# Trunk stage: which weight slots are split from fp32 and which are read back from the kept fp16 copy, and the numbering of the split pipeline

A Trainium2 kernel in raw Bass, reviewed for correctness before it was run.

## The reference

~~~python
import math
import jax, jax.numpy as jnp
from jax import lax
import numpy as np
D_MODEL = 1024
BATCH = 1
SEQ = 2048
DEPTH = 1
DEC_BATCH = 8
DEC_SEQ = 4
PAST_LEN = 8192
PAGE_SIZE = 128
HEAD_DIM = 64
MIX_WIDTH = D_MODEL
ATTN_SCALE = HEAD_DIM ** -0.5
H_A = MIX_WIDTH // 4 // HEAD_DIM
HKV_A = H_A // 2
WIN_A = 128
H_C = MIX_WIDTH // 4 // HEAD_DIM
HKV_C = H_C
C_BRANCHES = ((128, 1), (512, 4), (2048, 16))
WIN_C_MAX = 2048
D_INNER_B = MIX_WIDTH // 2
SSM_HEAD_DIM = 64
H_B = D_INNER_B // SSM_HEAD_DIM
SSM_GROUPS = 2
D_STATE = 128
CONV_K = 4
CONV_DIM = D_INNER_B + 2 * SSM_GROUPS * D_STATE
SSD_CHUNK = 128
D_FF = 4 * D_MODEL
NUM_BUCKETS = 32
REL_MAX_DIST = 2048
BLOCK = 128
EPS = 1e-6
IN_SPLITS = (H_A * HEAD_DIM, HKV_A * HEAD_DIM, HKV_A * HEAD_DIM,
             H_C * HEAD_DIM, HKV_C * HEAD_DIM, HKV_C * HEAD_DIM,
             D_INNER_B, CONV_DIM, H_B)
IN_COLS = sum(IN_SPLITS)
kernel_name = "hymba_swa_ssd_dilated_decoder_step"
def rms_normalize(x):
    xf = x.astype(jnp.float32)
    return xf * lax.rsqrt(jnp.mean(xf * xf, axis=-1, keepdims=True) + EPS)
def rmsnorm(x, g):
    return (rms_normalize(x) * g.astype(jnp.float32)).astype(x.dtype)
def t5_bucket(dist):
    max_exact = NUM_BUCKETS // 2
    d = jnp.maximum(dist, 0)
    df = jnp.maximum(d, 1).astype(jnp.float32)
    large = max_exact + (jnp.log(df / max_exact) / math.log(REL_MAX_DIST / max_exact)
                         * (NUM_BUCKETS - max_exact)).astype(jnp.int32)
    return jnp.where(d < max_exact, d, jnp.minimum(large, NUM_BUCKETS - 1))
def rel_bias(dist, table):
    return jnp.moveaxis(table[t5_bucket(dist)].astype(jnp.float32), -1, 0)
def softmax_with_sink(logits, valid, sink):
    masked = jnp.where(valid, logits, -jnp.inf)
    m = jnp.max(masked, axis=-1, keepdims=True)
    if sink is not None:
        m = jnp.maximum(m, sink)
    p = jnp.exp(masked - m)
    den = jnp.sum(p, axis=-1, keepdims=True)
    if sink is not None:
        den = den + jnp.exp(sink - m)
    return p / den, (m + jnp.log(den))[..., 0]
def banded_attention(q, k, v, window, dil, table, sink):
    assert window <= BLOCK
    n, L, H, dh = q.shape
    hkv = k.shape[2]
    g = H // hkv
    nb = -(-L // BLOCK)
    lp = nb * BLOCK
    padw = ((0, 0), (0, lp - L), (0, 0), (0, 0))
    qb = jnp.pad(q, padw).astype(jnp.float32).reshape(n, nb, BLOCK, hkv, g, dh)
    def with_prev(x):
        xb = jnp.pad(x, padw).astype(jnp.float32).reshape(n, nb, BLOCK, hkv, dh)
        prev = jnp.pad(xb, ((0, 0), (1, 0), (0, 0), (0, 0), (0, 0)))[:, :nb]
        return jnp.concatenate([prev, xb], axis=2)
    kb = with_prev(k)
    vb = with_prev(v)
    qi = jnp.arange(BLOCK)[:, None]
    kj = jnp.arange(2 * BLOCK)[None, :]
    dist = BLOCK + qi - kj
    kpos = jnp.arange(nb)[:, None, None] * BLOCK - BLOCK + kj
    valid = (dist >= 0) & (dist <= window) & (kpos >= 0)
    bias = rel_bias(dist * dil, table).reshape(hkv, g, BLOCK, 2 * BLOCK)
    logits = jnp.einsum('nbqhgd,nbshd->nbhgqs', qb, kb) + bias
    sk = None if sink is None else sink.astype(jnp.float32).reshape(hkv, g, 1, 1)
    probs, lse = softmax_with_sink(logits, valid[None, :, None, None], sk)
    out = jnp.einsum('nbhgqs,nbshd->nbqhgd', probs, vb).reshape(n, lp, H, dh)[:, :L]
    lse = lse.transpose(0, 1, 4, 2, 3).reshape(n, lp, H)[:, :L]
    return out, lse
def dilated_banded_attention(q, k, v, window, dil, table):
    n, L = q.shape[:2]
    def to_res(x):
        return x.reshape(n, L // dil, dil, *x.shape[2:]).swapaxes(1, 2).reshape(n * dil, L // dil, *x.shape[2:])
    def from_res(x):
        return x.reshape(n, dil, L // dil, *x.shape[2:]).swapaxes(1, 2).reshape(n, L, *x.shape[2:])
    out, lse = banded_attention(to_res(q), to_res(k), to_res(v), window // dil, dil, table, None)
    return from_res(out), from_res(lse)
def gathered_window_attention(q, kbuf, vbuf, knew, vnew, window, dil, table, sink):
    n, T, H, dh = q.shape
    hkv = knew.shape[2]
    g = H // hkv
    kc = jnp.concatenate([kbuf, knew.astype(kbuf.dtype)], axis=1)
    vc = jnp.concatenate([vbuf, vnew.astype(vbuf.dtype)], axis=1)
    lbuf = kbuf.shape[1]
    steps = jnp.arange(window // dil + 1)
    idx = lbuf + jnp.arange(T)[:, None] - steps[None, :] * dil
    valid = idx >= 0
    idx = jnp.maximum(idx, 0)
    kg = kc[:, idx].astype(jnp.float32)
    vg = vc[:, idx].astype(jnp.float32)
    qg = q.astype(jnp.float32).reshape(n, T, hkv, g, dh)
    bias = rel_bias(steps * dil, table).reshape(hkv, g, -1)
    logits = jnp.einsum('nthgd,ntshd->nthgs', qg, kg) + bias
    sk = None if sink is None else sink.astype(jnp.float32).reshape(hkv, g, 1)
    probs, lse = softmax_with_sink(logits, valid[None, :, None, None, :], sk)
    out = jnp.einsum('nthgs,ntshd->nthgd', probs, vg).reshape(n, T, H, dh)
    return out, lse.reshape(n, T, H)
def causal_dwconv(xbc, prev, w, b):
    xpad = jnp.concatenate([prev.astype(xbc.dtype), xbc], axis=1)
    y = lax.conv_general_dilated(xpad, w[:, None, :].astype(xbc.dtype), (1,), 'VALID',
                                 dimension_numbers=('NWC', 'WIO', 'NWC'),
                                 feature_group_count=CONV_DIM)
    return y + b.astype(xbc.dtype), xpad[:, -(CONV_K - 1):]
def ssd_chunked(x, dt, A, Bm, Cm, h0):
    n, L, H, P = x.shape
    f32 = jnp.float32
    rep = H // Bm.shape[2]
    Bh = jnp.repeat(Bm.astype(f32), rep, axis=2)
    Ch = jnp.repeat(Cm.astype(f32), rep, axis=2)
    Q = min(SSD_CHUNK, L)
    nc = -(-L // Q)
    pad = nc * Q - L
    def chunks(t):
        t = jnp.pad(t, ((0, 0), (0, pad)) + ((0, 0),) * (t.ndim - 2))
        return t.reshape(n, nc, Q, *t.shape[2:])
    xc = chunks(x.astype(f32) * dt[..., None])
    ac = chunks(dt * A)
    Bc = chunks(Bh)
    Cc = chunks(Ch)
    acum = jnp.cumsum(ac, axis=2)
    causal = jnp.tril(jnp.ones((Q, Q), dtype=bool))
    seg = acum[:, :, :, None, :] - acum[:, :, None, :, :]
    decay = jnp.exp(jnp.where(causal[None, None, :, :, None], seg, -jnp.inf))
    scores = jnp.einsum('nclhd,ncshd->nclsh', Cc, Bc) * decay
    y_diag = jnp.einsum('nclsh,ncshp->nclhp', scores, xc)
    to_end = jnp.exp(acum[:, :, -1:, :] - acum)
    states = jnp.einsum('nclhd,nclhp->nchpd', Bc * to_end[..., None], xc)
    chunk_decay = jnp.exp(acum[:, :, -1, :])
    def step(h, inp):
        dec, st = inp
        return h * dec[..., None, None] + st, h
    h_last, h_prev = lax.scan(step, h0.astype(f32),
                              (chunk_decay.swapaxes(0, 1), states.swapaxes(0, 1)))
    h_prev = h_prev.swapaxes(0, 1)
    y_off = jnp.einsum('nclhd,nchpd->nclhp', Cc * jnp.exp(acum)[..., None], h_prev)
    y = (y_diag + y_off).reshape(n, nc * Q, H, P)[:, :L]
    return y, h_last
def hybrid_layer(h, W, l, past):
    n, L, _ = h.shape
    f32 = jnp.float32
    u = rmsnorm(h, W['norm_mix_g'][l])
    proj = u @ W['w_in'][l]
    offs = []
    acc = 0
    for s in IN_SPLITS[:-1]:
        acc += s
        offs.append(acc)
    qa, ka, va, qc, kc, vc, z, xbc, dt_raw = jnp.split(proj, offs, axis=-1)
    tab_a = W['rel_bias'][:, :H_A]
    tab_c = W['rel_bias'][:, H_A:]
    qa = rmsnorm(qa.reshape(n, L, H_A, HEAD_DIM), W['a_q_norm_g'][l]) * ATTN_SCALE
    ka = rmsnorm(ka.reshape(n, L, HKV_A, HEAD_DIM), W['a_k_norm_g'][l])
    va = va.reshape(n, L, HKV_A, HEAD_DIM)
    if past is None:
        oa, _ = banded_attention(qa, ka, va, WIN_A, 1, tab_a, W['a_sinks'][l])
    else:
        oa, _ = gathered_window_attention(qa, past[0], past[1], ka, va, WIN_A, 1, tab_a, W['a_sinks'][l])
    qc = rmsnorm(qc.reshape(n, L, H_C, HEAD_DIM), W['c_q_norm_g'][l]) * ATTN_SCALE
    kc = rmsnorm(kc.reshape(n, L, HKV_C, HEAD_DIM), W['c_k_norm_g'][l])
    vc = vc.reshape(n, L, HKV_C, HEAD_DIM)
    outs, lses = [], []
    for window, dil in C_BRANCHES:
        if past is None:
            o, s = dilated_banded_attention(qc, kc, vc, window, dil, tab_c)
        else:
            o, s = gathered_window_attention(qc, past[2], past[3], kc, vc, window, dil, tab_c, None)
        outs.append(o)
        lses.append(s)
    wts = jax.nn.softmax(jnp.stack(lses, axis=-1), axis=-1)
    oc = jnp.einsum('nlhbd,nlhb->nlhd', jnp.stack(outs, axis=-2), wts)
    conv_prev = jnp.zeros((n, CONV_K - 1, CONV_DIM), h.dtype) if past is None else past[5]
    h0 = jnp.zeros((n, H_B, SSM_HEAD_DIM, D_STATE), f32) if past is None else past[4]
    xbc_c, conv_new = causal_dwconv(xbc, conv_prev, W['conv_w'][l], W['conv_b'][l])
    xbc_c = jax.nn.silu(xbc_c)
    xs, bm, cm = jnp.split(xbc_c, [D_INNER_B, D_INNER_B + SSM_GROUPS * D_STATE], axis=-1)
    xs = xs.reshape(n, L, H_B, SSM_HEAD_DIM)
    dt = jax.nn.softplus(dt_raw.astype(f32) + W['dt_bias'][l].astype(f32))
    A = -jnp.exp(W['a_log'][l].astype(f32))
    y, h_last = ssd_chunked(xs, dt, A, bm.reshape(n, L, SSM_GROUPS, D_STATE),
                            cm.reshape(n, L, SSM_GROUPS, D_STATE), h0)
    y = y + W['d_skip'][l].astype(f32)[:, None] * xs.astype(f32)
    gated = (y.reshape(n, L, D_INNER_B) * jax.nn.silu(z.astype(f32))).reshape(n, L, SSM_GROUPS, -1)
    ob = (rms_normalize(gated).reshape(n, L, D_INNER_B) * W['ssm_norm_g'][l].astype(f32)).astype(h.dtype)
    mixed = jnp.concatenate([oa.reshape(n, L, -1).astype(h.dtype), ob,
                             oc.reshape(n, L, -1).astype(h.dtype)], axis=-1)
    h = h + mixed @ W['w_out'][l]
    u2 = rmsnorm(h, W['norm_mlp_g'][l])
    h = h + jnp.square(jax.nn.relu(u2 @ W['w_up'][l])) @ W['w_down'][l]
    if past is None:
        la = min(WIN_A, L)
        lc = min(WIN_C_MAX, L)
        st = (ka[:, L - la:], va[:, L - la:], kc[:, L - lc:], vc[:, L - lc:],
              h_last.astype(h.dtype), conv_new)
    else:
        st = (ka, va, kc, vc, h_last.astype(h.dtype), conv_new)
    return h, st
def run_trunk(x, W, past):
    h = x
    per_layer = []
    for l in range(DEPTH):
        past_l = None if past is None else tuple(c[l] for c in past)
        h, st = hybrid_layer(h, W, l, past_l)
        per_layer.append(st)
    stacked = tuple(jnp.stack([st[i] for st in per_layer]) for i in range(6))
    return h, stacked
def setup_inputs(seed: int = 0) -> dict:
    key = jax.random.key(seed)
    ks = jax.random.split(key, 32)
    f32 = jnp.float32
    def nrm(k, shape, scale):
        return jax.random.normal(k, shape, f32) * scale
    def gain(k, shape):
        return 1.0 + 0.05 * jax.random.normal(k, shape, f32)
    la = min(WIN_A, PAST_LEN)
    lc = min(WIN_C_MAX, PAST_LEN)
    dt0 = jnp.exp(jax.random.uniform(ks[20], (DEPTH, H_B), f32, math.log(1e-3), math.log(1e-1)))
    dt_bias = dt0 + jnp.log(-jnp.expm1(-dt0))
    a_log = jnp.log(jax.random.uniform(ks[21], (DEPTH, H_B), f32, 1.0, 16.0))
    return {
        'x_prompt': nrm(ks[0], (BATCH, SEQ, D_MODEL), 1.0),
        'x_sample': nrm(ks[1], (DEC_BATCH, DEC_SEQ, D_MODEL), 1.0),
        'cache_a_k': nrm(ks[2], (DEPTH, DEC_BATCH, la, HKV_A, HEAD_DIM), 1.0),
        'cache_a_v': nrm(ks[3], (DEPTH, DEC_BATCH, la, HKV_A, HEAD_DIM), 1.0),
        'cache_c_k': nrm(ks[4], (DEPTH, DEC_BATCH, lc, HKV_C, HEAD_DIM), 1.0),
        'cache_c_v': nrm(ks[5], (DEPTH, DEC_BATCH, lc, HKV_C, HEAD_DIM), 1.0),
        'state_ssm': nrm(ks[6], (DEPTH, DEC_BATCH, H_B, SSM_HEAD_DIM, D_STATE), 0.1),
        'state_conv': nrm(ks[7], (DEPTH, DEC_BATCH, CONV_K - 1, CONV_DIM), 1.0),
        'norm_mix_g': gain(ks[8], (DEPTH, D_MODEL)),
        'w_in': nrm(ks[9], (DEPTH, D_MODEL, IN_COLS), D_MODEL ** -0.5),
        'a_q_norm_g': gain(ks[10], (DEPTH, HEAD_DIM)),
        'a_k_norm_g': gain(ks[11], (DEPTH, HEAD_DIM)),
        'a_sinks': nrm(ks[12], (DEPTH, H_A), 0.5),
        'c_q_norm_g': gain(ks[13], (DEPTH, HEAD_DIM)),
        'c_k_norm_g': gain(ks[14], (DEPTH, HEAD_DIM)),
        'rel_bias': nrm(ks[15], (NUM_BUCKETS, H_A + H_C), 0.5),
        'conv_w': nrm(ks[16], (DEPTH, CONV_K, CONV_DIM), CONV_K ** -0.5),
        'conv_b': nrm(ks[17], (DEPTH, CONV_DIM), 0.02),
        'dt_bias': dt_bias,
        'a_log': a_log,
        'd_skip': gain(ks[18], (DEPTH, H_B)),
        'ssm_norm_g': gain(ks[19], (DEPTH, D_INNER_B)),
        'w_out': nrm(ks[22], (DEPTH, MIX_WIDTH, D_MODEL), 0.5 * MIX_WIDTH ** -0.5),
        'norm_mlp_g': gain(ks[23], (DEPTH, D_MODEL)),
        'w_up': nrm(ks[24], (DEPTH, D_MODEL, D_FF), D_MODEL ** -0.5),
        'w_down': nrm(ks[25], (DEPTH, D_FF, D_MODEL), 0.5 * D_FF ** -0.5),
    }
def reference(x_prompt, x_sample, cache_a_k, cache_a_v, cache_c_k, cache_c_v, state_ssm, state_conv,
              norm_mix_g, w_in, a_q_norm_g, a_k_norm_g, a_sinks, c_q_norm_g, c_k_norm_g, rel_bias,
              conv_w, conv_b, dt_bias, a_log, d_skip, ssm_norm_g, w_out, norm_mlp_g, w_up, w_down):
    W = {
        'norm_mix_g': norm_mix_g, 'w_in': w_in,
        'a_q_norm_g': a_q_norm_g, 'a_k_norm_g': a_k_norm_g, 'a_sinks': a_sinks,
        'c_q_norm_g': c_q_norm_g, 'c_k_norm_g': c_k_norm_g, 'rel_bias': rel_bias,
        'conv_w': conv_w, 'conv_b': conv_b, 'dt_bias': dt_bias, 'a_log': a_log,
        'd_skip': d_skip, 'ssm_norm_g': ssm_norm_g, 'w_out': w_out,
        'norm_mlp_g': norm_mlp_g, 'w_up': w_up, 'w_down': w_down,
    }
    y_prompt, st_p = run_trunk(x_prompt, W, None)
    past = (cache_a_k, cache_a_v, cache_c_k, cache_c_v, state_ssm, state_conv)
    y_sample, st_s = run_trunk(x_sample, W, past)
    p_a_k, p_a_v, p_c_k, p_c_v, p_ssm, p_conv = st_p
    s_a_k, s_a_v, s_c_k, s_c_v, s_ssm, s_conv = st_s
    return (y_prompt, y_sample, p_a_k, p_a_v, p_c_k, p_c_v, p_ssm, p_conv,
            s_a_k, s_a_v, s_c_k, s_c_v, s_ssm, s_conv)
_drawn_inputs = setup_inputs
def setup_inputs(seed=0):
    import zlib
    import numpy as np
    out = dict(_drawn_inputs(seed))
    spreads = {}
    factors = {'a_q_norm_g': 23.749,
     'a_sinks': 200.0,
     'c_q_norm_g': 25.134,
     'rel_bias': 2.843,
     'd_skip': 5.497,
     'ssm_norm_g': 3.305,
     'norm_mlp_g': 2.758}
    for name, (base, spread) in spreads.items():
        noise = np.random.default_rng([zlib.crc32(name.encode()), seed]).standard_normal(out[name].shape)
        drawn = base * np.exp(spread * noise) if base else spread * noise
        out[name] = __import__('jax').numpy.asarray(drawn.astype(out[name].dtype))
    for name, factor in factors.items():
        out[name] = (out[name] * factor).astype(out[name].dtype)
    return out
~~~

## The kernel before

This version produced NaN or inf:

~~~text
NonfiniteError: scratch_kept_w has 262144 nan elements, 100%
~~~

Parts that the change does not touch are left out, as marked.

~~~python
from contextlib import ExitStack
import math
import numpy as np
import concourse.bass as bass
from concourse import mybir
from concourse.alu_op_type import AluOpType as ALU
ACT = mybir.ActivationFunctionType
AX = mybir.AxisListType
F32 = mybir.dt.float32
F16 = mybir.dt.float16
BF16 = mybir.dt.bfloat16
P = 128
D = 1024
KT = D // P
SEQ, DEC_N, DEC_T = 2048, 8, 4
NS = DEC_N * DEC_T
TOK = SEQ + NS
NT = SEQ // P
HD = 64
STATE = 128
HB = 8
COLS = 2824
QKV = 1280
ZX = 1536
TC = QKV + HB
FF = 4096
WS = 64.0
HS = 4.0
EPS = 1e-6
NEG = -1e30
DILS = (1, 4, 16)
WIN = 128
LINE = 384
OROW = 264
class Alloc:
# ... lines 36 to 40 left out
    def sb(self, name, shape, dt=F32):
        return self.ctx.enter_context(self.nc.sbuf_tensor(f"{self.stage}_{name}", shape, dt))
    def ps(self, name, shape, dt=F32):
        return self.ctx.enter_context(self.nc.psum_tensor(f"{self.stage}_{name}", shape, dt))
    def sem(self, name):
        self.own.append(self.nc.alloc_semaphore(f"{self.stage}_{name}"))
# ... lines 47 to 57 left out
    def release(self):
        for s in self.own:
            self.nc.release_semaphore(s)
# ... lines 61 to 64 left out
def project(nc, io, before):
    with ExitStack() as ctx:
# ... lines 67 to 106 left out
        tok_out = [nc.alloc_semaphore(f"proj_tok_out{i}") for i in range(2)]
        conv_out = a.sem("conv_out")
        N_CONST = 8
# ... lines 110 to 118 left out
        with nc.Block() as block:
            @block.sync
            def _(sp):
# ... lines 122 to 139 left out
                for i in range(2 * KT):
                    if i >= 2:
                        sp.wait_ge(w_hi_done, i - 1)
                        sp.wait_ge(w_lo_done, i - 1)
                    sp.dma_start(w_raw[:, i % 2, :], w_src[:, i // 2, (i % 2) * half:(i % 2 + 1) * half]).then_inc(w_in[i % 2], 16)
                sp.dma_start(raw_s[:, :, :, 0:3].rearrange("p k n t -> p (k n) t"), io["state_conv"].rearrange("p k n t -> p (k n) t")).then_inc(conv_out, 16)
                blocks(sp, body)
# ... lines 147 to 173 left out
            def _(act):
                act.wait_ge(eps_set, 1)
                act.wait_ge(const_in, 16 * N_CONST)
                def head_rms_of(n, j, nt):
                    t = 4 * n + j
                    act.wait_ge(head_sum, t + 1)
                    act.activation(hrr[0:nt, j % 2, :], hss[0:nt, j % 2, :], ACT.Ln, bias=eps[0:nt, :], scale=1.0 / HD).then_inc(head_log, 1)
                    act.wait_ge(head_log, t + 1)
                    act.activation(hrr[0:nt, j % 2, :], hrr[0:nt, j % 2, :], ACT.Exp, scale=-0.5).then_inc(head_rms, 1)
                def rms(n, tiles, nt):
                    for j in range(tiles):
# ... lines 185 to 190 left out
                    act.wait_ge(squared, 4 * n + tiles)
                    act.activation(ss[0:nt, 0:tiles], ss[0:nt, 0:tiles], ACT.Ln, bias=eps[0:nt, :], scale=1.0 / D).then_inc(logged, 1)
                    act.wait_ge(logged, n + 1)
                    act.activation(rr[0:nt, 0:tiles], ss[0:nt, 0:tiles], ACT.Exp, scale=-0.5).then_inc(rms_ready, 1)
                def store(n, s, w):
                    act.wait_ge(col_ready, 12 * n + s + 1)
# ... lines 197 to 199 left out
                def body(n, tiles, nt, prompt):
# ... lines 201 to 203 left out
                    for k in range(KT):
                        act.wait_ge(turned_done, KT * n + k + 1)
                        act.activation(u_hi[:, k, 0:w], turned[k % 2][:, 0:w], ACT.Copy, scale=g_mix[:, k:k + 1]).then_inc(hi_done, 1)
                    def silu_of(c):
                        act.wait_ge(conv_done, KT * n + c + 1)
# ... lines 209 to 213 left out
                    for c in range(12):
                        act.wait_ge(col_done, 12 * n + c + 1)
                        if c < 4:
                            if known_at_least(n, 1):
                                act.wait_ge(col_out[c % 4], 16 * 3 * n)
                            act.activation(col[:, c, 0:w], colp[c % 2][:, 0:w], ACT.Silu, scale=1.0 / WS).then_inc(col_ready, 1)
                            if c >= 1:
                                store(n, c - 1, w)
                            continue
                        k = c - 4
                        if prompt:
                            if known_at_least(n, 1):
                                act.wait_ge(conv_done, KT * (n - 1) + k + 1)
                            act.activation(raw[:, k, 3:3 + w], colp[c % 2][:, 0:w], ACT.Copy, scale=1.0 / WS).then_inc(col_taken, 1)
                        else:
                            act.activation(raw_s[:, k, :, 3:7], colp[c % 2][:, 0:w].rearrange("p (n t) -> p n t", t=DEC_T),
                                           ACT.Copy, scale=1.0 / WS).then_inc(col_taken, 1)
                        if k >= 2:
                            silu_of(k - 2)
# ... lines 233 to 235 left out
                    for j in range(tiles):
                        for q in range(3):
# ... lines 238 to 242 left out
                            act.activation(tok[0:nt, j % 2, q * 512:q * 512 + qw], tokp[(3 * j + q) % 4][0:nt, 0:qw],
                                           ACT.Copy, scale=1.0 / WS).then_inc(tok_taken, 1)
                        if j >= 1:
                            head_rms_of(n, j - 1, nt)
                    head_rms_of(n, tiles - 1, nt)
                rms(0, 4, P)
                for i in range(2 * KT):
                    act.wait_ge(w_in[i % 2], 16 * (i // 2 + 1))
                    act.activation(w_hi[:, i // 2, (i % 2) * half:(i % 2 + 1) * half], w_raw[:, i % 2, :], ACT.Copy, scale=WS).then_inc(w_hi_done, 1)
                blocks(act, body)
                for s in range(4):
                    act.wait_ge(col_out[s], 16 * 3 * (NT // 4 + 1))
            @block.vector
            def _(dve):
# ... lines 257 to 319 left out
                for i in range(2 * KT):
                    dve.wait_ge(w_hi_done, i + 1)
                    c = slice((i % 2) * half, (i % 2 + 1) * half)
                    dve.scalar_tensor_tensor(w_lo[:, i // 2, c], w_raw[:, i % 2, :], WS, w_hi[:, i // 2, c], ALU.mult, ALU.subtract).then_inc(w_lo_done, 1)
                blocks(dve, body)
            @block.tensor
# ... lines 326 to 371 left out
def scan(nc, io, before):
    with ExitStack() as ctx:
        a = Alloc(nc, ctx, "scan", before)
        NC = NT + 1
        A_, NACUM, DT, DT_END, DECAY = range(5)
# ... lines 377 to 429 left out
        N_CONST = 9
# ... lines 431 to 446 left out
        with nc.Block() as block:
# ... lines 448 to 499 left out
            def _(act):
# ... lines 501 to 503 left out
                act.wait_ge(dt_step, 3)
                act.activation(dt_e[:, :, :], dt_e[:, :, :], ACT.Exp, scale=-1.0).then_inc(dt_act, 1)
                act.wait_ge(dt_step, 4)
                act.activation(dt_l[:, :, :], dt_y[:, :, :], ACT.Ln).then_inc(dt_act, 1)
# ... lines 508 to 512 left out
                def first(c, u, nt):
                    if past(c):
                        act.wait_ge(h_done, c - 1)
                    act.wait_ge(b_turned, c + 1)
                    act.activation(b_tok[0:nt, u, :, :], psB[0:nt, :, :], ACT.Copy).then_inc(b_ready, 1)
                    if past(c):
                        act.wait_ge(c_ready, c - 1)
# ... lines 520 to 530 left out
                def third(c, u, nt):
                    act.wait_ge(g_done, c + 1)
                    if past(c):
                        act.wait_ge(m_ready, c - 1)
                    act.activation(rs[:, u, :, 0:nt], psG[:, 0:2, 0:nt], ACT.Ln, bias=eps[:, :], scale=1.0 / 256).then_inc(g_log, 1)
                    act.wait_ge(g_log, c + 1)
                    act.activation(rs[:, u, :, 0:nt], rs[:, u, :, 0:nt], ACT.Exp, scale=-0.5).then_inc(rs_ready, 1)
                    act.wait_ge(m_ready, c + 1)
                    if past(c):
                        act.wait_ge(mix_out[u], 32 * (c // 2) if isinstance(c, int) else 16 * (c - u))
                    act.activation(m_hi[:, u, :, 0:nt], m[:, u, :, 0:nt], ACT.Copy).then_inc(hi_ready, 1)
                chunks(act, first, second, third)
            @block.vector
# ... lines 544 to 759 left out
def attend(nc, io, before):
    with ExitStack() as ctx:
        a = Alloc(nc, ctx, "att", before)
        R = 4
# ... lines 764 to 785 left out
        N_CONST = 6
# ... lines 787 to 810 left out
        with nc.Block() as block:
# ... lines 812 to 847 left out
            def _(act):
                act.wait_ge(const_in, 16 * N_CONST)
                def load(kind, i, n, j, prev):
# ... lines 851 to 853 left out
                    act.wait_ge(turned, n + 1)
                    act.activation(qk_t[:, j, 0:w, :], psT[:, 0:w, :], ACT.Copy).then_inc(qk_ready, 1)
                def score(kind, i, n, j, prev):
                    cols = slice(0, 2 * P) if prev else slice(P, 2 * P)
# ... lines 858 to 862 left out
                def give(kind, i, n, j, prev):
                    for b in range(2):
# ... lines 865 to 869 left out
                        else:
                            src, dst = psP[b][:, 1::2, :], p_hi[:, j, 4 * b + 1:4 * b + 4:2, :]
                        act.activation(dst, src, ACT.Copy).then_inc(hi_ready, 1)
                tiles(act, load, score, give)
            @block.vector
# ... lines 875 to 907 left out
            def _(pe):
# ... lines 909 to 932 left out
                def give(kind, i, n, j, prev):
# ... lines 934 to 944 left out
                    for h in range(4):
# ... lines 946 to 949 left out
                        for half in halves:
                            slot = j if half else (j - 1) % R
                            cols = slice(vc, vc + HD)
                            for k, (ps, vs) in enumerate(((p_hi, v_hi), (p_hi, v_lo), (p_lo, v_hi))):
                                last = pe.matmul(psO[:, h * HD:(h + 1) * HD], ps[:, j, 2 * h + half, :], vs[:, slot, cols],
                                                 start=half == halves[0] and k == 0, stop=half == 1 and k == 2)
# ... lines 956 to 958 left out
def join(nc, io, before):
    with ExitStack() as ctx:
# ... lines 961 to 975 left out
        STEPS = 12
# ... lines 977 to 988 left out
        with nc.Block() as block:
# ... lines 990 to 1002 left out
            def _(act):
# ... lines 1004 to 1006 left out
                def highs(n, u):
                    act.wait_ge(turned, n + 1)
                    if known_at_least(n, 2):
                        act.wait_ge(out[u], uses(n, u, 64))
                    act.activation(hi[:, u, :, :], ps[u][:, :, :], ACT.Copy).then_inc(hi_ready, 1)
                def store(n, u):
                    for tile, of, ready in ((hi, hi_of, hi_ready), (lo, lo_of, lo_ready)):
# ... lines 1014 to 1067 left out
def attend_sample(nc, io, before):
    with ExitStack() as ctx:
        a = Alloc(nc, ctx, "smp", before)
        NQ, NH, KC = 8, 14, 9
# ... lines 1072 to 1118 left out
        N_CONST = 4 + 32
# ... lines 1120 to 1129 left out
        with nc.Block() as block:
# ... lines 1131 to 1167 left out
            def _(act):
                act.wait_ge(const_in, 16 * N_CONST)
                act.wait_ge(q_turned, 1)
                act.activation(q_hi[:, :, :], psQ[:, :, :], ACT.Copy).then_inc(q_hi_ready, 1)
                def split_k(n, u):
                    act.wait_ge(k_in[u], arrived(n, u, 32))
                    if past(n):
                        act.wait_ge(s_done, n - 1)
                    act.activation(ka_hi[:, u, :, :], ka[:, u, :, :], ACT.Copy)
                    act.activation(kc_hi[:, u, :, :], kc[:, u, :, :], ACT.Copy).then_inc(k_hi_ready, 1)
                sequences(act, split_k)
                act.wait_ge(step, 4)
# ... lines 1180 to 1183 left out
                act.wait_ge(p_turned, 1)
                act.activation(pt_hi[:, :, :], psP[:, :, :].rearrange("p k (h t) -> p (k h) t", t=NS), ACT.Copy)
                act.activation(pn_hi[:, :, :], psM[:, :, :].rearrange("p k (h t) -> p (k h) t", t=NS), ACT.Copy).then_inc(pt_hi_ready, 1)
                def split_v(n, u):
                    act.wait_ge(v_in[u], arrived(n, u, 32))
                    if past(n):
                        act.wait_ge(o_done, n - 1)
                    act.activation(v_hi[:, u, :], v[:, u, :], ACT.Copy).then_inc(v_hi_ready, 1)
                sequences(act, split_v)
                act.wait_ge(o_sum, 1)
                act.activation(o_hi[:, :, :], ot[:, :, :], ACT.Copy).then_inc(o_hi_ready, 1)
            @block.gpsimd
            def _(pool):
# ... lines 1197 to 1204 left out
            def _(dve):
# ... lines 1206 to 1212 left out
                def split_k(n, u):
                    if past(n):
                        dve.wait_ge(s_done, n - 1)
                    for i, q in enumerate((q_hi, q_lo)):
                        last = dve.tensor_copy(qn[:, u, i, :, :], q[:, 0:NQ, bass.ds(n * DEC_T, DEC_T)])
                    last.then_inc(qn_ready, 1)
# ... lines 1219 to 1251 left out
                def split_v(n, u):
                    if past(n):
                        dve.wait_ge(o_done, n - 1)
                    for i, q in enumerate((pt_hi, pt_lo)):
                        last = dve.tensor_copy(pc[:, u, i, :, :], q[:, :, bass.ds(n * DEC_T, DEC_T)])
                    last.then_inc(pc_ready, 1)
# ... lines 1258 to 1268 left out
            def _(pe):
                pe.wait_ge(const_in, 16 * N_CONST)
                cols = [64 * i for i in range(4)] + [512 + 64 * i for i in range(4)] + [256, 320] + [768 + 64 * i for i in range(4)]
                for i, c in enumerate(cols):
                    last = pe.transpose(psQ[:, i, :], tok[:, c:c + HD], ident[0:NS, 0:NS])
                last.then_inc(q_turned, 1)
                pe.wait_ge(q_ready, 1)
                def thrice(out, l_hi, l_lo, r_hi, r_lo, start, stop):
                    for i, (l, r) in enumerate(((l_hi, r_hi), (l_hi, r_lo), (l_lo, r_hi))):
                        last = pe.matmul(out, l, r, start=start and i == 0, stop=stop and i == 2)
                    return last
# ... lines 1280 to 1337 left out
PIECES = (((0, 512),), ((512, 512),), ((1024, 512),), ((1536, 256), (1792, 288)))
NB = len(PIECES)
BW = 544
HF = 16
NBANK = 4
def trunk(nc, io, before):
    with ExitStack() as ctx:
        a = Alloc(nc, ctx, "trunk", before)
        R, RW, AHEAD = 8, 3, 3
        ring = a.sb("ring", [P, R, 8, 2, P], F16)
        w_raw = a.sb("w_raw", [P, RW, 8, P])
        h = a.sb("h", [P, 2, KT, BW])
        u_hi = a.sb("u_hi", [P, KT, BW], F16)
# ... lines 1351 to 1369 left out
        kept_w = nc.dram_tensor("scratch_kept_w", (72, P, 8 * 2 * P), F16).ap()
        const_in, made, x_in, mix_in = (a.sem(s) for s in ("const_in", "made", "x_in", "mix_in"))
        raw_in, ring_in, kept = a.sems("raw_in", RW), a.sems("ring_in", R), a.sems("kept", R)
        hi_split, lo_split = a.sem("hi_split"), a.sem("lo_split")
        o_done, o_taken, sq_ready, summed, g_done, g_log, rs_ready = (
            a.sem(s) for s in ("o_done", "o_taken", "sq_ready", "summed", "g_done", "g_log", "rs_ready"))
# ... lines 1376 to 1379 left out
        N_CONST = 2
# ... lines 1381 to 1385 left out
        def pieces(b):
            return [(i, s - start(b), w) for i, (s, w) in enumerate(PIECES[b])]
        def plan():
            for m in range(KT):
# ... lines 1390 to 1411 left out
        SLOTS_OF = {"out": 1, "up": 1, "down": 2}
        first_slot, slot_at, order = {}, [], {}
        freed, bank_of, slot_free = [], {}, []
        counts = dict.fromkeys(("out", "sum", "up", "down", "y", "tail", "act", "dve"), 0)
        for kind, b, i in units:
            first_slot[kind, b, i] = len(slot_at)
            for q in range(SLOTS_OF.get(kind, 0)):
                slot_at.append((kind, b, i, q))
            for p, _, _ in pieces(b) if kind in ("out", "sum", "up", "down") else [(0, 0, 0)]:
                order[kind, b, i, p] = counts[kind]
                bank_of[kind, b, i, p] = len(freed)
                counts[kind] += 1
                n = counts[kind]
                if kind in ("y", "tail"):
                    who = "act" if i % 2 else "dve"
                    counts[who] += 1
                    freed.append((y_act if i % 2 else y_dve, counts[who]))
                else:
                    freed.append(({"out": o_taken, "sum": g_log, "up": r_ready, "down": d_added}[kind], n))
            for q in range(SLOTS_OF.get(kind, 0)):
                slot_free.append(({"out": o_done, "up": u_done, "down": d_done}[kind], counts[kind]))
        y_no = [(kind, b, i) for kind, b, i in units if kind in ("y", "tail")]
        def taken_by(kind, b, i):
            sem, n = freed[bank_of[kind, b, i, 0]]
            return sem, n
        def raw(q):
            return q < 72
        def home(q):
            kind, b, i, part = slot_at[q]
            return i if kind == "out" else 8 + i if kind == "up" else 40 + 2 * i + part
        def raw_src(q):
            kind, b, i, part = slot_at[q]
            if kind == "out":
                return io["w_out"][:, i * P:(i + 1) * P].rearrange("(k p) c -> p k c", p=P)
            if kind == "up":
                return io["w_up"][:, i * P:(i + 1) * P].rearrange("(k p) c -> p k c", p=P)
            rows = ((i // KT) * HF + 8 * part) * P
            m = i % KT
            return io["w_down"][rows:rows + 8 * P, m * P:(m + 1) * P].rearrange("(k p) c -> p k c", p=P)
        def loads(q):
            return sum(1 for j in range(q % R, q + 1, R) if not raw(j))
        def stores(q):
            return sum(1 for j in range(q % R, q + 1, R) if raw(j))
        def tiles(b, off, w):
            return [(t, t * P - off, min(P, width(b) - t * P)) for t in range(off // P, -(-(off + w) // P))]
        def y_at(eng, kind, b, i):
            n = sum(1 for k in y_no[:y_no.index((kind, b, i)) + 1])
            eng.wait_ge(y_done, n)
            if kind == "y" and KT * b + i >= 4:
                eng.wait_ge(y_out[i % 4], 16 * ((KT * b + i) // 4))
        with nc.Block() as block:
            @block.sync
            def _(sp):
                sp.dma_start(ident[:, :], io["ident"]).then_inc(const_in, 16)
                sp.dma_start(g[:, :], io["norm_mlp_g"]).then_inc(const_in, 16)
                def load_tokens(b):
                    if b:
                        sp.wait_ge(o_done, order["out", b - 1, KT - 1, len(PIECES[b - 1]) - 1] + 1)
                    s, w = start(b), width(b)
                    for i in range(2):
                        sp.dma_start(mix[:, i, :, 0:w], mix_of[i][:, :, s:s + w]).then_inc(mix_in, 16)
                    sp.dma_start(x[:, 0:4, :], io["x"][s:s + 512, :].rearrange("(t p) d -> p t d", p=P)).then_inc(x_in, 16)
                    if w > 512:
                        sp.dma_start(x[0:w - 512, 4, :], io["x"][s + 512:s + w, :]).then_inc(x_in, 16)
                def fetch(q):
                    if q >= R:
                        sp.wait_ge(*slot_free[q - R])
                        if raw(q - R):
                            sp.wait_ge(kept[q % R], 16 * stores(q - R))
                    if raw(q):
                        if q >= RW:
                            sp.wait_ge(lo_split, q - RW + 1)
                        sp.dma_start(w_raw[:, q % RW, :, :], raw_src(q)).then_inc(raw_in[q % RW], 16)
                    else:
                        sp.dma_start(ring[:, q % R, :, :, :].rearrange("p k i c -> p (k i c)"), kept_w[home(q), :, :]).then_inc(ring_in[q % R], 16)
                def keep(q):
                    if raw(q):
                        sp.wait_ge(lo_split, q + 1)
                        sp.dma_start(kept_w[home(q), :, :], ring[:, q % R, :, :, :].rearrange("p k i c -> p (k i c)")).then_inc(kept[q % R], 16)
                def give(kind, b, i):
                    sp.wait_ge(*taken_by(kind, b, i))
                    if kind == "y":
                        s = start(b)
                        sp.dma_start(io["y"][s:s + 512, i * P:(i + 1) * P].rearrange("(t p) c -> p t c", p=P), yt[:, i % 4, :, :]).then_inc(y_out[i % 4], 16)
                    else:
                        sp.dma_start(io["y"][SEQ:TOK, i * 512:(i + 1) * 512], yt_s[:, i, :]).then_inc(ys_out, 16)
                load_tokens(0)
                fetched = 0
                waiting = []
                for n, (kind, b, i) in enumerate(units):
                    upto = min(first_slot[kind, b, i] + R - 1, len(slot_at))
                    while fetched < upto:
                        fetch(fetched)
                        if fetched >= 2:
                            keep(fetched - 2)
                        fetched += 1
                    if kind == "sum" and b + 1 < NB:
                        load_tokens(b + 1)
                    if n >= 2 and units[n - 2][0] in ("y", "tail"):
                        give(*units[n - 2])
                for unit in units[-2:]:
                    give(*unit)
                for i in range(4):
                    sp.wait_ge(y_out[i], 16 * 2 * NB)
                sp.wait_ge(ys_out, 32)
            @block.gpsimd
            def _(pool):
                a.clear_last(pool)
                pool.memset(ones[:, :], 1.0).then_inc(made, 1)
                pool.memset(eps[:, :], EPS).then_inc(made, 1)
                pool.wait_ge(const_in, 16 * N_CONST)
                pool.tensor_scalar(ident_w[:, :], ident[:, :], WS, None, ALU.mult).then_inc(made, 1)
                for kind, b, i in units:
                    if kind == "out" and i:
                        pool.wait_ge(sq_ready, order["out", b, i, len(PIECES[b]) - 1] + 1)
                        if i >= 2:
                            pool.wait_ge(summed, (KT - 1) * b + i - 1)
                        w = width(b)
                        pool.tensor_tensor(ssum[:, 0:w], ssum[:, 0:w], sq[:, i % 2, 0:w], ALU.add).then_inc(summed, 1)
            @block.scalar
            def _(act):
                act.wait_ge(const_in, 16 * N_CONST)
                act.wait_ge(made, 3)
                act.preload_act_table_set("natural_log_exp_and_others")
                def split(q):
                    if q < len(slot_at) and raw(q):
                        act.wait_ge(raw_in[q % RW], 16 * (q // RW + 1))
                        act.activation(ring[:, q % R, :, 0, :], w_raw[:, q % RW, :, :], ACT.Copy, scale=WS).then_inc(hi_split, 1)
                def out(b, m):
                    for p, off, w in pieces(b):
                        n = order["out", b, m, p]
                        bank = banks[bank_of["out", b, m, p] % NBANK]
                        act.wait_ge(o_done, n + 1)
                        act.activation(h[:, b % 2, m, off:off + w], bank[:, 0:w], ACT.Copy, scale=1.0 / WS).then_inc(o_taken, 1)
                        if m == 0:
                            if b and p == 0:
                                act.wait_ge(g_done, order["sum", b - 1, 0, len(PIECES[b - 1]) - 1] + 1)
                            dst = ssum
                        else:
                            if (KT - 1) * b + m >= 3 and p == 0:
                                act.wait_ge(summed, (KT - 1) * b + m - 2 if m >= 3 else (KT - 1) * b)
                            dst = sq[:, m % 2, :]
                        act.activation(dst[:, off:off + w], bank[:, 0:w], ACT.Square, scale=1.0 / WS).then_inc(sq_ready, 1)
                def norm(b):
                    for p, off, w in pieces(b):
                        n = order["sum", b, 0, p]
                        bank = banks[bank_of["sum", b, 0, p] % NBANK]
                        act.wait_ge(g_done, n + 1)
                        act.activation(rs[:, off:off + w], bank[:, 0:w], ACT.Ln, bias=eps[:, :], scale=1.0 / D).then_inc(g_log, 1)
                    act.wait_ge(g_log, order["sum", b, 0, len(PIECES[b]) - 1] + 1)
                    w = width(b)
                    act.activation(rs[:, 0:w], rs[:, 0:w], ACT.Exp, scale=-0.5).then_inc(rs_ready, 1)
                    for m in range(KT):
                        act.wait_ge(un_ready, KT * b + m + 1)
                        act.activation(u_hi[:, m, 0:w], un[:, m % 2, 0:w], ACT.Copy).then_inc(uh_ready, 1)
                def square(b, f, p, off, w):
                    n = order["up", b, f, p]
                    act.wait_ge(r_ready, n + 1)
                    act.activation(r_hi[:, f % HF, off:off + w], r[:, n % 2, 0:w], ACT.Square).then_inc(rh_ready, 1)
                def up(b, f):
                    for p, off, w in pieces(b):
# ... lines 1573 to 1575 left out
                        if n >= 2:
                            act.wait_ge(r2_ready, n - 1)
                        act.activation(r[:, n % 2, 0:w], bank[:, 0:w], ACT.Relu, scale=1.0 / (WS * HS)).then_inc(r_ready, 1)
                        square(b, f, p, off, w)
                def take(kind, b, i):
                    n = order[kind, b, i, 0]
                    bank = banks[bank_of[kind, b, i, 0] % NBANK]
                    y_at(act, kind, b, i)
                    if kind == "y":
                        act.activation(yt[:, i % 4, :, :].rearrange("p t c -> p (t c)"), bank[:, :], ACT.Copy).then_inc(y_act, 1)
                    else:
                        act.activation(yt_s[:, i, :], bank[0:NS, :], ACT.Copy).then_inc(y_act, 1)
                for q in range(AHEAD):
                    split(q)
                for kind, b, i in units:
                    for q in range(SLOTS_OF.get(kind, 0)):
                        split(first_slot[kind, b, i] + AHEAD + q)
                    if kind == "out":
                        out(b, i)
                    elif kind == "sum":
                        norm(b)
                    elif kind == "up":
                        up(b, i)
                    elif kind in ("y", "tail") and i % 2:
                        take(kind, b, i)
            @block.vector
            def _(dve):
                dve.wait_ge(const_in, 16 * N_CONST)
                def split(q):
                    if q < len(slot_at) and raw(q):
                        dve.wait_ge(hi_split, q + 1)
                        dve.scalar_tensor_tensor(ring[:, q % R, :, 1, :], w_raw[:, q % RW, :, :], WS, ring[:, q % R, :, 0, :],
                                                 ALU.mult, ALU.subtract).then_inc(lo_split, 1)
                def norm(b):
                    w = width(b)
                    dve.wait_ge(rs_ready, b + 1)
                    def low(m):
                        dve.wait_ge(uh_ready, KT * b + m + 1)
                        dve.tensor_tensor(u_lo[:, m, 0:w], un[:, m % 2, 0:w], u_hi[:, m, 0:w], ALU.subtract).then_inc(ul_ready, 1)
                    for m in range(KT):
                        if b or m >= 2:
                            dve.wait_ge(ul_ready, KT * b + m - 1)
                        dve.scalar_tensor_tensor(un[:, m % 2, 0:w], h[:, b % 2, m, 0:w], g[:, m:m + 1], rs[:, 0:w], ALU.mult, ALU.mult).then_inc(un_ready, 1)
                        if m:
                            low(m - 1)
                    low(KT - 1)
                def up(b, f):
                    for p, off, w in pieces(b):
                        n = order["up", b, f, p]
                        dve.wait_ge(r_ready, n + 1)
                        if n >= 2:
                            dve.wait_ge(rl_ready, n - 1)
                        dve.tensor_tensor(r2[:, n % 2, 0:w], r[:, n % 2, 0:w], r[:, n % 2, 0:w], ALU.mult).then_inc(r2_ready, 1)
                        dve.wait_ge(rh_ready, n + 1)
                        dve.wait_ge(r2_ready, n + 1)
                        dve.tensor_tensor(r_lo[:, f % HF, off:off + w], r2[:, n % 2, 0:w], r_hi[:, f % HF, off:off + w], ALU.subtract).then_inc(rl_ready, 1)
                def down(b, i):
                    m = i % KT
                    for p, off, w in pieces(b):
# ... lines 1635 to 1639 left out
                        here = h[:, b % 2, m, off:off + w]
                        dve.scalar_tensor_tensor(here, bank[:, 0:w], HS * HS / WS, here, ALU.mult, ALU.add).then_inc(d_added, 1)
                def take(kind, b, i):
                    bank = banks[bank_of[kind, b, i, 0] % NBANK]
# ... lines 1644 to 1647 left out
                        dve.tensor_copy(yt_s[:, i, :], bank[0:NS, :]).then_inc(y_dve, 1)
                for q in range(AHEAD):
                    split(q)
                for kind, b, i in units:
                    for q in range(SLOTS_OF.get(kind, 0)):
                        split(first_slot[kind, b, i] + AHEAD + q)
                    if kind == "sum":
                        norm(b)
                    elif kind == "up":
                        up(b, i)
                    elif kind == "down":
                        down(b, i)
                    elif kind in ("y", "tail") and not i % 2:
                        take(kind, b, i)
            @block.tensor
            def _(pe):
                pe.wait_ge(made, 3)
                def begin(kind, b, i, p):
                    at = bank_of[kind, b, i, p]
                    if at >= NBANK:
                        pe.wait_ge(*freed[at - NBANK])
                    return banks[at % NBANK]
                def weights(q):
                    if raw(q):
                        pe.wait_ge(lo_split, q + 1)
                    else:
                        pe.wait_ge(ring_in[q % R], 16 * loads(q))
                    return ring[:, q % R, :, :, :]
                def thrice(bank, w, k, hi, lo, first, last):
                    for j, (part, s) in enumerate(((0, hi), (0, lo), (1, hi))):
                        ins = pe.matmul(bank, w[:, k, part, :], s, start=first and j == 0, stop=last and j == 2, skip_group_check=True)
                    return ins
                def out(b, m):
                    if m == 0:
                        pe.wait_ge(x_in, 16 * (b + 1) + (16 if b == NB - 1 else 0))
                        pe.wait_ge(mix_in, 32 * (b + 1))
                    w_s = weights(first_slot["out", b, m])
                    for p, off, w in pieces(b):
                        bank = begin("out", b, m, p)
                        for j, (t, at, rows) in enumerate(tiles(b, off, w)):
                            pe.matmul(bank[:, at:at + rows], x[0:rows, t, m * P:(m + 1) * P], ident_w[0:rows, 0:rows], start=j == 0, stop=False,
                                      skip_group_check=True)
                        for k in range(KT):
                            last = thrice(bank[:, 0:w], w_s, k, mix[:, 0, k, off:off + w], mix[:, 1, k, off:off + w], False, k == KT - 1)
                        last.then_inc(o_done, 1)
                def total(b):
                    for p, off, w in pieces(b):
                        bank = begin("sum", b, 0, p)
                        pe.wait_ge(summed, (KT - 1) * (b + 1))
# ... lines 1697 to 1717 left out
                def turn(b, m):
                    bank = begin("y", b, m, 0)
                    pe.wait_ge(d_added, order["down", b, KT + m, len(PIECES[b]) - 1] + 1)
                    for t in range(4):
                        last = pe.transpose(bank[:, t * P:(t + 1) * P], h[:, b % 2, m, t * P:(t + 1) * P], ident[:, :])
                    last.then_inc(y_done, 1)
                def tail(b, half):
                    bank = begin("tail", b, half, 0)
                    pe.wait_ge(d_added, order["down", b, KT + 4 * half + 3, len(PIECES[b]) - 1] + 1)
                    for k in range(4):
                        last = pe.transpose(bank[0:NS, k * P:(k + 1) * P], h[:, b % 2, 4 * half + k, 512:BW], ident[:, :])
# ... lines 1729 to 1752 left out
def constants():
# ... lines 1754 to 1756 left out
    hot = np.zeros((33, 3, LINE), np.float32)
    for i, dil in enumerate(DILS):
        hot[32, i, ~seen] = NEG
        hot[bucket(dist[seen] * dil), i, np.flatnonzero(seen)] = 1.0
# ... lines 1761 to 1765 left out
    out["masks_s"] = np.tile(np.stack([cross, other], axis=1), (4, 1, 1)).astype(np.float32)
# ... lines 1767 to 1800 left out
OUTS = {"y": (TOK, D), "tok": (TOK, TC), "p_conv": (P, KT, 3), "s_conv": (P, KT, DEC_N, 3), "p_ssm": (STATE, 512), "s_ssm": (STATE, DEC_N, 512)}
SCRATCH = {"zs": ((512, TOK), F32), "xc": ((D, TOK), F32), "mix_hi": ((D, TOK), F16), "mix_lo": ((D, TOK), F16),
           "lines": ((16, P, LINE), F32), "sums": ((4, SEQ, OROW), F32)}
def kernel(**inputs):
# ... lines 1805 to 1808 left out
    io = {k: nc.dram_tensor(f"in_{k}", v.shape, mybir.dt.from_np(v.dtype), kind="ExternalInput").ap() for k, v in arrays.items()}
    for k, shape in OUTS.items():
        io[k] = nc.dram_tensor(f"out_{k}", shape, F32, kind="ExternalOutput").ap()
    for k, (shape, dt) in SCRATCH.items():
        io[k] = nc.dram_tensor(f"scratch_{k}", shape, dt).ap()
# ... lines 1814 to 1831 left out
~~~

## The change

In the trunk, each weight tile is loaded in fp32 and split into fp16 high and low parts once, for the first token block. It is then stored to `scratch_kept_w`, and later blocks reload it from there. Because the plan mixes units of neighbouring blocks, the change calls a slot raw when its unit belongs to block 0, not when its position is below 72. Raw slots get their own running number `raw_no`, which drives the `w_raw` ring and the waits on `raw_in`, `hi_split` and `lo_split`; the position `q` still drives the weight ring.

~~~diff
--- before.py
+++ after.py
@@ -1433,10 +1433,11 @@
         y_no = [(kind, b, i) for kind, b, i in units if kind in ("y", "tail")]
         def taken_by(kind, b, i):
             sem, n = freed[bank_of[kind, b, i, 0]]
             return sem, n
+        raw_no = {q: n for n, q in enumerate(q for q in range(len(slot_at)) if slot_at[q][1] == 0)}
         def raw(q):
-            return q < 72
+            return q in raw_no
         def home(q):
             kind, b, i, part = slot_at[q]
             return i if kind == "out" else 8 + i if kind == "up" else 40 + 2 * i + part
         def raw_src(q):
@@ -1478,16 +1479,17 @@
                         sp.wait_ge(*slot_free[q - R])
                         if raw(q - R):
                             sp.wait_ge(kept[q % R], 16 * stores(q - R))
                     if raw(q):
-                        if q >= RW:
-                            sp.wait_ge(lo_split, q - RW + 1)
-                        sp.dma_start(w_raw[:, q % RW, :, :], raw_src(q)).then_inc(raw_in[q % RW], 16)
+                        n = raw_no[q]
+                        if n >= RW:
+                            sp.wait_ge(lo_split, n - RW + 1)
+                        sp.dma_start(w_raw[:, n % RW, :, :], raw_src(q)).then_inc(raw_in[n % RW], 16)
                     else:
                         sp.dma_start(ring[:, q % R, :, :, :].rearrange("p k i c -> p (k i c)"), kept_w[home(q), :, :]).then_inc(ring_in[q % R], 16)
                 def keep(q):
                     if raw(q):
-                        sp.wait_ge(lo_split, q + 1)
+                        sp.wait_ge(lo_split, raw_no[q] + 1)
                         sp.dma_start(kept_w[home(q), :, :], ring[:, q % R, :, :, :].rearrange("p k i c -> p (k i c)")).then_inc(kept[q % R], 16)
                 def give(kind, b, i):
                     sp.wait_ge(*taken_by(kind, b, i))
                     if kind == "y":
@@ -1534,10 +1536,11 @@
                 act.wait_ge(made, 3)
                 act.preload_act_table_set("natural_log_exp_and_others")
                 def split(q):
                     if q < len(slot_at) and raw(q):
-                        act.wait_ge(raw_in[q % RW], 16 * (q // RW + 1))
-                        act.activation(ring[:, q % R, :, 0, :], w_raw[:, q % RW, :, :], ACT.Copy, scale=WS).then_inc(hi_split, 1)
+                        n = raw_no[q]
+                        act.wait_ge(raw_in[n % RW], 16 * (n // RW + 1))
+                        act.activation(ring[:, q % R, :, 0, :], w_raw[:, n % RW, :, :], ACT.Copy, scale=WS).then_inc(hi_split, 1)
                 def out(b, m):
                     for p, off, w in pieces(b):
                         n = order["out", b, m, p]
                         bank = banks[bank_of["out", b, m, p] % NBANK]
@@ -1602,10 +1605,11 @@
             def _(dve):
                 dve.wait_ge(const_in, 16 * N_CONST)
                 def split(q):
                     if q < len(slot_at) and raw(q):
-                        dve.wait_ge(hi_split, q + 1)
-                        dve.scalar_tensor_tensor(ring[:, q % R, :, 1, :], w_raw[:, q % RW, :, :], WS, ring[:, q % R, :, 0, :],
+                        n = raw_no[q]
+                        dve.wait_ge(hi_split, n + 1)
+                        dve.scalar_tensor_tensor(ring[:, q % R, :, 1, :], w_raw[:, n % RW, :, :], WS, ring[:, q % R, :, 0, :],
                                                  ALU.mult, ALU.subtract).then_inc(lo_split, 1)
                 def norm(b):
                     w = width(b)
                     dve.wait_ge(rs_ready, b + 1)
@@ -1668,9 +1672,9 @@
                         pe.wait_ge(*freed[at - NBANK])
                     return banks[at % NBANK]
                 def weights(q):
                     if raw(q):
-                        pe.wait_ge(lo_split, q + 1)
+                        pe.wait_ge(lo_split, raw_no[q] + 1)
                     else:
                         pe.wait_ge(ring_in[q % R], 16 * loads(q))
                     return ring[:, q % R, :, :, :]
                 def thrice(bank, w, k, hi, lo, first, last):
~~~

## The check

The check is the build for the chip, then a run in the instruction-level simulator with its race detector on. The run must end, and the outputs must be finite and agree with the reference within bounds. The ways it can end:

A. it passes
B. a data race: two accesses to the same memory (SBUF, PSUM or DRAM) that nothing orders, a PSUM bank conflict among them
C. a semaphore race: a wait that different increments can meet, or an increment or clear that is not ordered with a wait and can change what the wait sees
D. deadlock or hang: instructions wait on each other for ever, whether the build finds the cycle, the simulator stops, or the run times out
E. NaN or inf turns up in an output or on the way
F. wrong values: finite, but they differ from the reference by more than the check allows
G. a read of memory that was never written or still holds another tile's data, or an access out of bounds
H. the build refuses the kernel: no space, an operand or instruction that the hardware rules do not allow, or a check of the builder such as low-precision accumulation
I. the chip stops the program with an error

## The review, before the run

**Cause of the old NaN.** 262144 elements are 128 × 2048, exactly one slot of `scratch_kept_w`. With `q < 72` and an interleaved plan, some block-0 slot sat at or beyond 72 and was read from a home nobody had stored. `slot_at[q][1] == 0` now selects 8 + 32 + 16·2 = 72 slots. `home` maps them one to one onto 0..71, so every home gets exactly one store.

**kept_w, DRAM write then read.** `keep(q0)` increments `kept[q0 % R]`. `fetch(q0 + R)` waits for `16 * stores(q0)` on the same SP queue whenever `raw(q - R)`. A block-1 reader of that home lies far more than eight slots later, so the store has landed before the load is issued. Safe.

**w_raw, 3 slots.** Raw number n goes to `n % RW` after `lo_split >= n - RW + 1`. Vector's split n-3 itself waited on `hi_split`, so both readers are done. Scalar waits `16 * (n // RW + 1)`, which is the (n // 3 + 1)-th load of that slot, and only one load per semaphore is in flight. Safe.

**ring, 8 slots.** `fetch(q)` waits `slot_free[q - R]`, and also the kept store if that slot was raw. A raw slot's writers are ordered behind this through `raw_in`, a reloaded slot's DMA directly. `ring_in` waits use `loads(q)`, which counts only non-raw slots of that residue. A raw slot following a reloaded one, or the reverse, is counted correctly.

**Consistency of numbering.** `hi_split` and `lo_split` are incremented once per raw slot, in slot order. The visible waits in `fetch`, `keep`, Vector `split` and PE `weights` all use `raw_no`. No visible wait on those two still uses `q`.

**Deadlock.**
- At a unit whose first slot is f, SP fetches up to f+6. The w_raw wait needs the third raw before it, at slot f+3 or lower, which is split no later than the unit holding f.
- `keep(f+4)` needs the split made at the unit holding f+1. That depends only on weights already fetched.
- Gaps between raw slots only move the needed split earlier.
- Gives lag by two units, while `yt` has four slots. No cycle found.

**Values.** The reload returns the same fp16 bytes that were split, so later blocks see identical weights. Shapes and dtypes are unchanged.

**Least trusted place.** An "out" bank is released by `o_taken`, attached to the Copy into `h`. The Square that follows reads the same bank and increments only `sq_ready`. PE's `begin` four banks later waits only for `o_taken`.
- In block 0, where the bank's next user is another out, PE also waits `lo_split` for slot s+4. Scalar makes that split after the Square of slot s, which closes the gap.
- With reloaded weights in blocks 1 to 3 that path is gone, so on paper the Square's read and the next matmul's write lack an explicit edge.
- In time the margin is wide. The three bank uses in between, in a run of outs, each take 24 fp16 matmuls plus the identity products, several microseconds, while the Square takes well under one. By PE's wait, later `o_taken` increments will normally have happened, and they follow the Square on Scalar.
- The two-piece last block would lack the edge even if every slot were split: with back-to-back outs, bank at+4 belongs to slot s+2, which is split before the Square. The weakness therefore need not come from this change.
- Releasing on `sq_ready` would be strictly right.

**Other reuse.**
- `u_hi` and `u_lo` are rewritten after `g_done`, behind earlier PE work, provided the next sum follows the ups.
- `sq` and `ssum` are guarded by `summed` and `g_done`.
- `un` is guarded by `ul_ready`, `r` by `r2_ready` and `r_ready`, and `r2` by `rl_ready`.
- `x` and `mix` are guarded by `o_done`.

The hidden plan and PE bodies remain unverified.

Chances: A 62%, B 23%, C 2%, D 4%, E 3%, F 3%, G 1%, H 1%, I 1%.
Forecast: A.

## The result

The version failed with a data race.

~~~text
PsumBankConflict: PSUM bank conflict (core 0): PE WRITE(trunk_bank2) and the earlier Activation READ(trunk_bank2) both use PSUM bank 2, partitions 0-31, and nothing orders them: the earlier instruction is Activation instruction #1199 and engine PE is only synchronized with Activation instructions through #1198. Two engines may not access one 2048-byte PSUM bank within the same 32-partition quadrant at the same time, reads included and whether or not their bytes overlap (here partitions 0-127 on Activation and 0-127 on PE): the bank is one single-ported RAM per partition and the hardware does not arbitrate. On trn2 the NEFF runs to completion and NRT reports TRAINIUM_NC_ERROR_TYPE_PSUM_COLLISION (NRT_EXEC_COMPLETED_WITH_ERR, code 1004), a colliding read can return corrupted data and a colliding Activation or DVE write is mostly dropped; measured for every pairing of a PE write, an Activation read or write and a DVE read or write in one block, clean across quadrants and across banks. Order the two with a semaphore wait, or put them on different banks. (neuron-cc's scheduler fences such pairs, in a pass concourse does not run; Tile serializes the accesses to each PSUM bank.)
Prior Instruction I-10908 : ACT Activation wait:S[trunk_g_done]>=1 out=[dt.float32@trunk_ssum_set:[[544, 128], [1, 512]]] in=[dt.float32@trunk_bank2_set:[[512, 128], [1, 512]], 0, 0.015625, 0] func=ActivationFunctionType.Square  update:S[trunk_sq_ready]++1
Current Instruction I-14942 :  PE Matmult wait:S[trunk_o_taken]>=9 out=[dt.float32@trunk_bank2_set:[[512, 128], [1, 128]]] in=[dt.float32@trunk_ident_w_set:[[128, 128], [1, 128]], dt.float32@trunk_x_set+256:[[5120, 128], [1, 128]]] start_tensor_calc=True stop_tensor_calc=False tile_size=(128, 128) tile_position=(0, 0) 
~~~

## The repair

A later version passed the same check. Against the failing version:

~~~diff
--- before.py
+++ after.py
@@ -1421,19 +1421,19 @@
                 order[kind, b, i, p] = counts[kind]
                 bank_of[kind, b, i, p] = len(freed)
                 counts[kind] += 1
                 n = counts[kind]
                 if kind in ("y", "tail"):
                     who = "act" if i % 2 else "dve"
                     counts[who] += 1
                     freed.append((y_act if i % 2 else y_dve, counts[who]))
                 else:
-                    freed.append(({"out": o_taken, "sum": g_log, "up": r_ready, "down": d_added}[kind], n))
+                    freed.append(({"out": sq_ready, "sum": g_log, "up": r_ready, "down": d_added}[kind], n))
             for q in range(SLOTS_OF.get(kind, 0)):
                 slot_free.append(({"out": o_done, "up": u_done, "down": d_done}[kind], counts[kind]))
         y_no = [(kind, b, i) for kind, b, i in units if kind in ("y", "tail")]
         def taken_by(kind, b, i):
             sem, n = freed[bank_of[kind, b, i, 0]]
             return sem, n
         raw_no = {q: n for n, q in enumerate(q for q in range(len(slot_at)) if slot_at[q][1] == 0)}
         def raw(q):
             return q in raw_no
~~~

## Why

**The fault.** An out unit's PSUM bank has two readers on Scalar. `out(b, m)` first copies the bank into `h` with `.then_inc(o_taken, 1)`. It then reads the same bank again with `ACT.Square` and `.then_inc(sq_ready, 1)`. The release table names only the first reader: `freed.append(({"out": o_taken, ...}[kind], n))`. PE's `begin` does `pe.wait_ge(*freed[at - NBANK])`, so that wait orders the next user of the bank after the Copy but not after the Square.

**Tying the message to trips.**
- The prior instruction is a Square into `ssum` that waits `trunk_g_done` >= 1. On Scalar only `m == 0` writes `ssum`, and the wait exists only for `b` above 0. `order["sum", 0, 0, 0] + 1` is 1, so this is `out(1, 0)`.
- Block 0 has one piece and eight outs, orders 0 to 7. `out(1, 0)` therefore has order 8 and its Copy makes `o_taken` 9. PE waits exactly `trunk_o_taken` >= 9.
- The PE operand is `x_set+256`. A row of `x` starts with tile t = 0, so 256 = m × 128 gives m = 2, and this is the first identity product of `out(1, 2)`. It is four bank uses after `out(1, 0)`, so both use `trunk_bank2`.
- PE is synchronized through Activation #1198, which fits the Copy. The Square is #1199.

**What the change had to do with it.** The release line is older than the change. For an out at slot s, Scalar splits slot s+4, if it is raw, in the next unit that has slots, hence after the Square of s. A PE wait on `lo_split` for a raw slot at s+4 or later therefore covered the Square by accident. Before the change every slot below 72 was raw, and the NaN implies that at least one of these belonged to a later block; if the slot of `out(1, 2)` was one and lay at s+4 or later, this pair was covered then. After it, block 1's slots are reloaded, and PE waits for `ring_in` instead. The message shows that no other wait carried PE past #1198.

**The repair.** Its one changed line replaces `o_taken` with `sq_ready` in `freed`. The count `n` still fits: the Square runs once per out piece, in both the `m == 0` and the other branch, as the Copy does. The Square follows the Copy on Scalar, so waiting for it covers both reads. This adds the missing edge and does not merely quiet the detector. The later version passed with `raw_no` unchanged, so that numbering was not at fault.

**Not settled.** The plan is not printed, so which units lie beside `out(1, 1)` between the two bank uses is unknown. Whether the version before would also have reported a conflict somewhere is not run. Its printed failure was the NaN.

## On a chip

It can do harm: the tool message and the Trainium skill, PSUM — Partial Sum Buffer, both say that the bank is not arbitrated, that the run ends with status 1004 and that a colliding read can return wrong data, here the sum of squares behind the norm. It needs the matmul to start writing before the Square has finished reading, and no run above shows whether it would.

## The review in hindsight

The review named the cause exactly. It wrote that the Square "reads the same bank and increments only `sq_ready`", that PE's `begin` "waits only for `o_taken`", that reloaded weights remove the covering `lo_split` path, and that releasing on `sq_ready` would be right. It still chose A.

The step that went wrong is: "In time the margin is wide." It went on: "By PE's wait, later `o_taken` increments will normally have happened, and they follow the Square on Scalar." That assumes the detector credits what has happened by then. A wait for 9 proves Scalar's work through the ninth Copy and nothing after it, and the check asks for an order. The message says PE is synchronized "only" through #1198.

With its own finding that no edge existed, the wait value `n` in `freed` against the Copy's increment was reason to forecast B before any run, although the hidden plan could still have supplied another edge.

The timing also rested on "a run of outs". The message puts `out(1, 2)` four bank uses after `out(1, 0)`, so only one of the three uses between them was an out.

## What to carry to other kernels

When one engine reads a PSUM bank several times, release it on the increment of the last read, and check that its count matches the table that hands out waits; readers on different engines must each be covered too, for example by a wait of their own or by a wait on a reader that itself waited for the others. When a change replaces a produced operand by a reloaded one, list the waits that disappear with the producer and ask which unrelated buffers they were also ordering. A wide margin in time does not close a missing edge: the detector counts what a wait proves, and the chip does not arbitrate a bank.
